# A change to a kernel

A Trainium2 kernel in Tile. Each change is traced through the code before it is run; then its result is given, and at the end why.

## The inputs

From the reference program:

~~~python
D_MODEL = 1024
BATCH = 1
SEQ = 512
DEPTH = 2
CHUNK = 64
MEM_LEN = 256
N_A_LAYERS = DEPTH // 2
N_B_LAYERS = DEPTH - N_A_LAYERS
MEM_HEADS = 4
MEM_HEAD_DIM = 64
MEM_W = MEM_HEADS * MEM_HEAD_DIM
MAIN_W = D_MODEL - MEM_W
CONV_W = MAIN_W
CONV_K = 3
DIFF_HEAD_DIM = 64
DIFF_HEADS = MAIN_W // (2 * DIFF_HEAD_DIM)
DIFF_QK = DIFF_HEADS * DIFF_HEAD_DIM
ROPE_DIM = DIFF_HEAD_DIM // 4
ROPE_THETA = 500000.0
D_FF = 4 * D_MODEL
Q_BLOCK = 128
EPS = 1e-6
SUBLN_EPS = 1e-5
kernel_name = "yoco_shortconv_diffattn_memory_trunk"
_drawn_inputs = setup_inputs
def setup_inputs(seed: int = 0) -> dict:
    key = jax.random.key(seed)
    ks = jax.random.split(key, 24)
    f32 = jnp.float32
    nrm = lambda k, shp, sc: jax.random.normal(k, shp, f32) * sc
    gain = lambda k, shp: 1.0 + 0.02 * jax.random.normal(k, shp, f32)
    return {
        "x": nrm(ks[0], (BATCH, SEQ, D_MODEL), 1.0),
        "mem": nrm(ks[1], (BATCH, MEM_LEN, D_MODEL), 1.0),
        "norm_mix": gain(ks[2], (DEPTH, D_MODEL)),
        "norm_mlp": gain(ks[3], (DEPTH, D_MODEL)),
        "a_w_in": nrm(ks[4], (N_A_LAYERS, D_MODEL, 3 * CONV_W + MEM_W), D_MODEL ** -0.5),
        "a_conv": nrm(ks[5], (N_A_LAYERS, CONV_K, CONV_W), CONV_K ** -0.5),
        "b_w_q": nrm(ks[6], (N_B_LAYERS, D_MODEL, 2 * DIFF_QK + MEM_W), D_MODEL ** -0.5),
        "b_q_norm": gain(ks[7], (N_B_LAYERS, DIFF_HEAD_DIM)),
        "b_lam": nrm(ks[8], (N_B_LAYERS, 4, DIFF_HEAD_DIM), 0.1),
        "b_subln": gain(ks[9], (N_B_LAYERS, 2 * DIFF_HEAD_DIM)),
        "kv_norm": gain(ks[10], (D_MODEL,)),
        "w_kv": nrm(ks[11], (D_MODEL, 2 * DIFF_QK + MAIN_W), D_MODEL ** -0.5),
        "k_norm": gain(ks[12], (DIFF_HEAD_DIM,)),
        "mem_norm": gain(ks[13], (D_MODEL,)),
        "w_mem_kv": nrm(ks[14], (DEPTH, D_MODEL, 2 * MEM_W), D_MODEL ** -0.5),
        "mem_q_norm": gain(ks[15], (DEPTH, MEM_HEAD_DIM)),
        "mem_k_norm": gain(ks[16], (DEPTH, MEM_HEAD_DIM)),
        "w_o": nrm(ks[17], (DEPTH, MAIN_W + MEM_W, D_MODEL), (MAIN_W + MEM_W) ** -0.5),
        "w_up": nrm(ks[18], (DEPTH, D_MODEL, D_FF), D_MODEL ** -0.5),
        "w_down": nrm(ks[19], (DEPTH, D_FF, D_MODEL), 0.5 * D_FF ** -0.5),
    }
def setup_inputs(seed=0):
    import zlib
    import numpy as np
    out = dict(_drawn_inputs(seed))
    spreads = {}
    factors = {'norm_mlp': 4.361,
     'b_q_norm': 8.0,
     'b_subln': 148.742,
     'kv_norm': 6.126,
     'k_norm': 8.0,
     'mem_norm': 8.0,
     'mem_q_norm': 8.0,
     'mem_k_norm': 8.0}
    for name, (base, spread) in spreads.items():
        noise = np.random.default_rng([zlib.crc32(name.encode()), seed]).standard_normal(out[name].shape)
        drawn = base * np.exp(spread * noise) if base else spread * noise
        out[name] = __import__('jax').numpy.asarray(drawn.astype(out[name].dtype))
    for name, factor in factors.items():
        out[name] = (out[name] * factor).astype(out[name].dtype)
    return out
~~~

## The kernel

This version passes the check below. Parts that the changes do not touch are left out, as marked.

~~~python
import heapq
from contextlib import ExitStack
import numpy as np
import concourse.bass as bass
import concourse.tile as tile
from concourse import mybir
from concourse._compat import with_exitstack
F32 = mybir.dt.float32
F32R = mybir.dt.float32r
AF = mybir.ActivationFunctionType
ALU = mybir.AluOpType
AX = mybir.AxisListType
PSUM = bass.MemoryType.PSUM
P = 128
D = 1024
KT = D // P
S = 512
M = 256
NF = 4
CONV = 768
NH = 6
EPS = 1e-6
SUBLN_EPS = 1e-5
HSCALE = 0.125
LAM_INIT = 0.8 - 0.6 * float(np.exp(-0.3 * 1))
MASKED = -1.0e30
SHUF = [i + 8 if i < 8 else i - 8 if i < 16 else i for i in range(32)]
WO_A = (6, 7, 0, 1)
WO_B = (2, 3)
SEG = 4
EARLY = {"qB": 60, "kv": 60, "wo1": 60}
LO_ON_POOL = ("wo1",)
WARM = 9
SUMS, ROOTS, NEXT_ROOT, VT = 6, 8, 3, 3
MEM_PACE = (10, 8, 5)
PACE = (4, 7, 4, 4)
ROOT0 = 2
MEMA = 1
ROPE_INV = (1.0, 0.193922758102417, 0.03760603070259094, 0.00729266507551074, 0.001414213445968926,
            0.00027424818836152554, 5.3182957344688475e-05, 1.0313385246263351e-05)
LAYER_B = ([(0, t) for t in range(6)] + [(1, t) for t in range(5)] + [(2, t) for t in range(4)]
           + [(1, 5), (2, 4), (2, 5)])
WO1 = ([(d, k) for d in range(3) for k in WO_A] + [(d, k) for d in range(3) for k in WO_B]
       + [(d, k) for d in range(3, KT) for k in WO_A + WO_B])
WO2 = ([(d, 4) for d in range(6)] + [(d, 5) for d in range(6)]
       + [(d, 4) for d in range(6, KT)] + [(d, 5) for d in range(6, KT)])
def _unit_list():
    u = []
    u += [("qmA", t, KT) for t in range(2)]
    for m in range(NH):
        if m == MEMA:
            u += [("mkv", 0, t, KT) for t in range(4)]
        u += [("win", CONV + m * P, KT), ("win", 2 * CONV + m * P, KT), ("win", m * P, KT)]
        if m == 3:
            u += [("mkv", 1, t, KT) for t in range(4)]
    u += [("woA", d, KT) for d in range(KT)]
    def mlp(l):
        r = []
        for q in range(NF):
            r += [("up", l, q * KT + f, KT) for f in range(KT)]
            r += [("dn", l, q, d, KT) for d in range(KT)]
        return r
    u += mlp(0)
    u += [("qB", 768 + t * P, KT) for t in range(2)]
    for p, t in LAYER_B:
        if t < 4:
            u += [("qB" if t < 2 else "kv", (t % 2) * 384 + p * P, KT)]
        else:
            u += [("kv", 768 + (2 * p + t - 4) * P, KT)]
    u += [("wo1", i, KT) for i in range(len(WO1) // KT)]
    u += [("wo2", i, KT) for i in range(len(WO2) // KT)]
    u += mlp(1)
    return u
UNITS = _unit_list()
OFFS = [0]
for _u in UNITS:
    OFFS.append(OFFS[-1] + P * P * _u[-1])
def _pack_weights(a_w_in, b_w_q, w_kv, w_mem_kv, w_o, w_up, w_down):
    wall = np.empty(OFFS[-1], np.float32)
    def cols(w, c0):
        return w[:, c0 : c0 + P].reshape(-1, P, P).transpose(1, 0, 2)
    for u, off in zip(UNITS, OFFS):
        kind = u[0]
        if kind == "qmA":
# ... lines 85 to 105 left out
C_MIX0, C_MIX1, C_MLP0, C_MLP1, C_KV, C_MEM = 0, 8, 16, 24, 32, 40
C_CONV = 48
C_QN, C_KN = 66, 68
C_MQ, C_MK = 70, 72
C_SUB = 74
C_LAM = 75
NCST = C_LAM + 256
def _pack_consts(norm_mix, norm_mlp, kv_norm, mem_norm, a_conv, b_q_norm, k_norm, mem_q_norm,
                 mem_k_norm, b_subln, b_lam):
    c = np.zeros((P, NCST), np.float32)
    for c0, g in ((C_MIX0, norm_mix[0]), (C_MIX1, norm_mix[1]), (C_MLP0, norm_mlp[0]),
                  (C_MLP1, norm_mlp[1]), (C_KV, kv_norm), (C_MEM, mem_norm)):
# ... lines 118 to 123 left out
    for c0, g in ((C_QN, b_q_norm[0]), (C_KN, k_norm)):
        c[:, c0] = np.tile(g, 2)
        c[:, c0 + 1] = np.tile(g[partner], 2)
    for l in range(2):
        c[:, C_MQ + l] = np.tile(mem_q_norm[l], 2)
        c[:, C_MK + l] = np.tile(mem_k_norm[l], 2)
# ... lines 130 to 132 left out
def _shape_consts():
# ... lines 134 to 143 left out
    cs = np.zeros((P, 2, S), np.float32)
    cs[:, 0, :] = 1.0
    for b in (0, 64):
        cs[b : b + 8, 0] = cos
        cs[b + 8 : b + 16, 0] = cos
        cs[b : b + 8, 1] = -sin
        cs[b + 8 : b + 16, 1] = sin
    return t, cs
@with_exitstack
def trunk_kernel(ctx: ExitStack, tc: tile.TileContext, xT, memT, wall, cst, shp, csn, out):
    nc = tc.nc
    act, dve, pool, pe = nc.scalar, nc.vector, nc.gpsimd, nc.tensor
    nc.scalar.preload_act_table_set("natural_log_exp_and_others")
    def mk(name, bufs=1, space=None):
        kw = {"space": space} if space is not None else {}
        return ctx.enter_context(tc.tile_pool(name=name, bufs=bufs, **kw))
    cpool = mk("cpool")
    xpool = mk("xpool", 8)
    xspool = mk("xspool")
# ... lines 163 to 165 left out
    mpool = mk("mpool", 4)
    wpool = mk("wpool")
    tpool = mk("tpool")
    spool = mk("spool", 4)
    pg = mk("pg", 3, PSUM)
    pn = mk("pn", 1, PSUM)
    pm_ = mk("pm", 4, PSUM)
    ptr = po = psc = pm_
    halves = []
    first = {}
    for i, u in enumerate(UNITS):
        for h in range((u[-1] + SEG - 1) // SEG):
            first[(i, h)] = len(halves)
            halves.append((i, h))
    st = {"raw": {}, "w": {}, "dma": 0, "prep": 0}
    def dma_to(n, between=()):
        between = list(between)
        while st["dma"] <= min(n, len(UNITS) - 1):
            i = st["dma"]
            kind, nb = UNITS[i][0], UNITS[i][-1]
            r = wpool.tile([P, KT, P], F32, tag="raw", name="raw", bufs=3)
            src = wall[OFFS[i] : OFFS[i] + P * P * nb].rearrange("(p b n) -> p b n", p=P, n=P)
            step = SEG if i < 2 or kind in ("qB", "kv") else nb
            nc.sync.dma_start(out=r[:, :nb, :], in_=src) if step == nb else None
            for b0 in range(0, nb, step):
                rs = r[:, b0 : min(nb, b0 + step), :]
                if step < nb:
                    nc.sync.dma_start(out=rs, in_=src[:, b0 : min(nb, b0 + step), :])
                    for f in between[:2]:
                        f()
                    between = between[2:]
                if kind in ("qB", "kv"):
                    g0 = C_MIX1 if kind == "qB" else C_KV
                    pool.tensor_tensor(
                        out=rs, in0=rs,
                        in1=cs[:, g0 + b0 : g0 + b0 + step].unsqueeze(2).to_broadcast([P, step, P]),
                        op=ALU.mult)
            st["raw"][i] = r
            st["dma"] += 1
    def prep_to(n):
        while st["prep"] <= min(n, len(halves) - 1):
            i, h = halves[st["prep"]]
            with tc.high_priority(offset=EARLY.get(UNITS[i][0], 0)):
                dma_to(i + 1)
                r = st["raw"][i]
                b0, b1 = h * SEG, min(UNITS[i][-1], h * SEG + SEG)
                rs = r[:, b0:b1, :]
                wh = wpool.tile([P, SEG, P], F32R, tag="wh", name="wh", bufs=3)
                wl = wpool.tile([P, SEG, P], F32R, tag="wl", name="wl", bufs=3)
                n_ = b1 - b0
                act.activation(out=wh[:, :n_, :], in_=rs, func=AF.Copy)
                eng = pool if UNITS[i][0] in LO_ON_POOL else dve
                eng.tensor_tensor(out=wl[:, :n_, :], in0=rs, in1=wh[:, :n_, :].bitcast(F32), op=ALU.subtract)
            st["w"][(i, h)] = (wh, wl)
            st["prep"] += 1
    cur = {"u": 0}
    def weights(b):
        i, b = cur["u"] + b // KT, b % KT
        prep_to(first[(i, b // SEG)] + 2)
        wh, wl = st["w"][(i, b // SEG)]
        return wh[:, b % SEG, :], wl[:, b % SEG, :]
    def product(ps, w, src, start=True, stop=True):
        (wh, wl), (xh, xl) = w, src
        pe.matmul(out=ps, lhsT=wh, rhs=xh, start=start, stop=False)
        pe.matmul(out=ps, lhsT=wh, rhs=xl, start=False, stop=False)
        pe.matmul(out=ps, lhsT=wl, rhs=xh, start=False, stop=stop)
    def gemm_pieces(ps, srcs, order=range(KT), step=1):
        u = cur["u"]
        cur["u"] += 1
        for j, b in enumerate(order):
            prep_to(first[(u, b // SEG)] + 2)
            wh, wl = st["w"][(u, b // SEG)]
            product(ps, (wh[:, b % SEG, :], wl[:, b % SEG, :]), srcs[b], j == 0, j == len(order) - 1)
            if j % step == step - 1:
                yield
    def gemm(*a, **k):
        for _ in gemm_pieces(*a, **k):
            pass
    clock = {"now": 0.0, "n": 0}
    tasks = []
    def later(delay, task):
        heapq.heappush(tasks, (clock["now"] + delay, clock["n"], task))
        clock["n"] += 1
    def next_task():
        due, _, task = heapq.heappop(tasks)
        clock["now"] = max(clock["now"], due)
        d = next(task, None)
        if d is not None:
            later(d, task)
    def drive(*units):
        for u in units:
            for _ in u:
                clock["now"] += 1
                while tasks and tasks[0][0] <= clock["now"]:
                    next_task()
    def finish_tasks(done=lambda: False):
        while tasks and not done():
            next_task()
    jobs = []
    def submit(squares, sums):
        jobs.append((squares, sums))
        if len(jobs) == 1:
            later(0, serve())
    def serve():
        while jobs:
            squares, sums = jobs[0]
            parts = squares()
            yield SUMS
            sums(parts)
            jobs.pop(0)
    def gbank():
        return pg.tile([P, S], F32, tag="g", name="g")
    def split(hi, lo, src):
        act.activation(out=hi, in_=src, func=AF.Copy)
        dve.tensor_tensor(out=lo, in0=src, in1=hi.bitcast(F32), op=ALU.subtract)
    cs = cpool.tile([P, NCST], F32, name="cs")
    sh = cpool.tile([P, 128], F32, name="sh")
    onesr = cpool.tile([P, 128], F32R, name="onesr")
    ones_h = cpool.tile([P, 128], F32R, name="ones_h")
    indr = cpool.tile([P, 134], F32R, name="indr")
    er = cpool.tile([64, 512], F32R, name="er")
    y2 = cpool.tile([64, S], F32R, name="y2")
    rope = cpool.tile([P, 2, 2, S], F32, name="rope")
    eps_c = cpool.tile([P, 2], F32, name="eps_c")
    lam_t = cpool.tile([P, 4], F32, name="lam_t")
    sub_g = cpool.tile([P, 1], F32, name="sub_g")
    def load_consts():
        pool.memset(eps_c[:, 0:1], EPS)
        pool.memset(eps_c[:, 1:2], SUBLN_EPS)
        pool.memset(ones_h.bitcast(F32), 1.0 / P)
        pool.memset(indr.bitcast(F32), 0.0)
        pool.memset(indr[0:64, 6:7].bitcast(F32), 1.0 / 64)
        pool.memset(indr[64:128, 7:8].bitcast(F32), 1.0 / 64)
        nc.sync.dma_start(out=cs[:, 0:C_LAM], in_=cst[:, 0:C_LAM])
    def load_shape_consts():
        ind = tpool.tile([64, 512], F32, tag="att", name="ind", bufs=2)
        pool.memset(y2.bitcast(F32), 0.0)
        nc.sync.dma_start(out=sh, in_=shp[:, 0:128])
        nc.sync.dma_start(out=ind, in_=shp[0:64, 128:640])
        act.activation(out=er, in_=ind, func=AF.Copy)
    def head_gains():
        for c0, f in ((C_QN, HSCALE), (C_KN, 1.0), (C_MQ, HSCALE), (C_MK, 1.0)):
            g = cs[:, c0 : c0 + 2]
            act.activation(out=g, in_=g, func=AF.Copy, scale=-0.5 * f)
    def lam_consts():
        nc.sync.dma_start(out=cs[:, C_LAM:], in_=cst[:, C_LAM:])
        for m, c0 in ((0, C_QN), (1, C_KN)):
            nc.sync.dma_start(out=rope[:, m], in_=csn)
            for j in range(2):
                act.activation(out=rope[:, m, j, :], in_=rope[:, m, j, :], func=AF.Copy, scale=cs[:, c0 + j : c0 + j + 1])
        lt = spool.tile([P, 2, 64], F32, tag="lt", name="lt", bufs=1)
        lv = cs[:, C_LAM : C_LAM + 256].rearrange("p (a b d) -> p a b d", a=2, b=2)
        dve.tensor_tensor(out=lt, in0=lv[:, :, 0, :], in1=lv[:, :, 1, :], op=ALU.mult)
        dve.tensor_reduce(out=lam_t[:, 0:2], in_=lt, axis=AX.X, op=ALU.add)
        act.activation(out=lam_t[:, 0:2], in_=lam_t[:, 0:2], func=AF.Exp)
        dve.tensor_tensor(out=lam_t[:, 2:3], in0=lam_t[:, 1:2], in1=lam_t[:, 0:1], op=ALU.subtract)
        dve.tensor_scalar(out=lam_t[:, 2:3], in0=lam_t[:, 2:3], scalar1=-LAM_INIT, scalar2=None, op0=ALU.add)
        dve.tensor_scalar(out=sub_g, in0=cs[:, C_SUB : C_SUB + 1], scalar1=1.0 - LAM_INIT, scalar2=-0.5, op0=ALU.mult, op1=ALU.mult)
    def rsqrt(ms, rows, w, eps, y, tag="r"):
        a = tpool.tile([P, S], F32, tag=tag + "a", name="ra")[:rows, :w]
        y0 = tpool.tile([P, S], F32, tag=tag + "y", name="ry")[:rows, :w]
        act.activation(out=y0, in_=ms, func=AF.Ln, bias=eps_c[:rows, eps : eps + 1])
        act.activation(out=y0, in_=y0, func=AF.Exp, scale=-0.5)
        dve.scalar_tensor_tensor(out=a, in0=ms, scalar=eps_c[:rows, eps : eps + 1], in1=y0, op0=ALU.add, op1=ALU.mult)
        dve.scalar_tensor_tensor(out=a, in0=a, scalar=-0.5, in1=y0, op0=ALU.mult, op1=ALU.mult)
        dve.scalar_tensor_tensor(out=y, in0=a, scalar=1.5, in1=y0, op0=ALU.add, op1=ALU.mult)
    def rsqrt_m2(ms, rows, w, eps, tag="r"):
        a = tpool.tile([P, S], F32, tag=tag + "a", name="ra")[:rows, :w]
        y0 = tpool.tile([P, S], F32, tag=tag + "y", name="ry")[:rows, :w]
        act.activation(out=y0, in_=ms, func=AF.Ln, bias=eps_c[:rows, eps : eps + 1])
        act.activation(out=y0, in_=y0, func=AF.Exp, scale=-0.5)
        act.activation(out=a, in_=y0, func=AF.Square)
        dve.scalar_tensor_tensor(out=a, in0=ms, scalar=eps_c[:rows, eps : eps + 1], in1=a, op0=ALU.add, op1=ALU.mult)
        dve.scalar_tensor_tensor(out=a, in0=a, scalar=-3.0, in1=y0, op0=ALU.add, op1=ALU.mult)
        return a
    def x_tile():
        return xpool.tile([P, S], F32, tag="x", name="x")
    x = [x_tile() for _ in range(KT)]
    nrm = {}
    def norm_tile(k, src, g0, w, hi, lo, squares=True):
        if g0 is None:
            split(hi, lo, src)
        else:
            g = cs[:, g0 + k : g0 + k + 1]
            act.activation(out=hi, in_=src, func=AF.Identity, scale=g)
            dve.scalar_tensor_tensor(out=lo, in0=src, scalar=g, in1=hi.bitcast(F32), op0=ALU.mult, op1=ALU.subtract)
        if squares:
            norm_square(k, src, w)
    def norm_square(k, src, w, eng=None, by=None, tags=("sqf",)):
        def square(out):
            if by is None:
                act.activation(out=out, in_=src, func=AF.Square)
            else:
                by.tensor_tensor(out=out, in0=src, in1=src, op=ALU.mult)
        if k == 0:
            nrm["acc"] = tpool.tile([P, S], F32, tag="vt", name="acc")
            square(nrm["acc"][:, :w])
        else:
            acc = nrm["acc"][:, :w]
            sq = tpool.tile([P, S], F32, tag=tags[k % len(tags)], name="sqf")[:, :w]
            square(sq)
            eng = eng or (dve if k == KT - 1 else pool)
            eng.tensor_tensor(out=acc, in0=acc, in1=sq, op=ALU.add)
    def norm_split(w, acc=None):
        acc = nrm["acc"] if acc is None else acc
        ah = tpool.tile([P, S], F32R, tag="sqh", name="ah")
        al = tpool.tile([P, S], F32R, tag="sql", name="al")
        split(ah[:, :w], al[:, :w], acc[:, :w])
        return ah, al
    def norm_root(parts, w, rstd):
        ah, al = parts
        ss = po.tile([P, S], F32, tag="misc", name="ss")
        pe.matmul(out=ss[:, :w], lhsT=onesr, rhs=ah[:, :w], start=True, stop=False)
        pe.matmul(out=ss[:, :w], lhsT=onesr, rhs=al[:, :w], start=False, stop=True)
        rsqrt(ss[:, :w], P, w, 0, rstd)
    def xs_tiles():
        h = [xspool.tile([P, S], F32R, tag=f"xh{k}", name=f"xh{k}") for k in range(KT)]
        l = [xspool.tile([P, S], F32R, tag=f"xl{k}", name=f"xl{k}") for k in range(KT)]
        return list(zip(h, l))
    def new_rstd():
        return tpool.tile([P, S], F32, tag="rstd", name="rstd")
    class HeadNorm:
        def __init__(self, n, dst, gains, done):
            self.n, self.t, self.qn = n, 0, []
            self.dst, self.gains, self.done = dst, gains, done
        def add(self, src, then=None):
            self.qn.append(src)
            def squares():
                sf = tpool.tile([P, S], F32, tag="sqf", name="sf")
                sh_ = tpool.tile([P, S], F32R, tag="sqh", name="sh_")
                sl = tpool.tile([P, S], F32R, tag="sql", name="sl")
                act.activation(out=sh_, in_=src, func=AF.Square)
                act.activation(out=sf, in_=src, func=AF.Square)
                dve.tensor_tensor(out=sl, in0=sf, in1=sh_.bitcast(F32), op=ALU.subtract)
                if then is not None:
                    then()
                return sh_, sl
            submit(squares, self.sums)
        def sums(self, parts):
            t = self.t
            if t == 0:
                self.ss = pn.tile([P, S], F32, tag="misc", name="hss")
            ind = indr[:, 6 - 2 * t : 6 - 2 * t + 128]
            pe.matmul(out=self.ss, lhsT=ind, rhs=parts[0], start=t == 0, stop=False)
            pe.matmul(out=self.ss, lhsT=ind, rhs=parts[1], start=False, stop=t == self.n - 1)
            self.t += 1
            if self.t == self.n:
                later(0, self.roots())
        def roots(self):
# ... lines 415 to 417 left out
            for t, (qn, d, g) in enumerate(zip(self.qn, self.dst(), self.gains)):
                b = po.tile([P, S], F32, tag="misc", name="bc")
# ... lines 420 to 427 left out
    def qn_tile(layer):
        if layer == 0:
            return qpool.tile([P, S], F32, tag="q", name="qp")
        return xpool.tile([P, S], F32, tag="x", name="qp")
    def qkv_pair():
        return (qpool.tile([P, S], F32R, tag="q", name="qh"), qpool.tile([P, S], F32R, tag="q", name="ql"))
    def mkv_pair():
        return (mpool.tile([P, S], F32R, tag="m", name="mh"), mpool.tile([P, S], F32R, tag="m", name="ml"))
    def mem_queries(hn, srcs, rstd, layer):
        def one(t):
            ps = gbank()
            yield from gemm_pieces(ps, srcs)
            qn = qn_tile(layer)
            dve.tensor_tensor(out=qn, in0=ps, in1=rstd, op=ALU.mult)
            hn.add(qn)
        return [one(t) for t in range(2)]
    def mem_keys(hn, msrc, mrstd):
        ps = gbank()
        for t in range(2):
            yield from gemm_pieces(ps[:, t * M : (t + 1) * M], msrc, step=2)
        kn = qn_tile(0)
        mb = mrstd.unsqueeze(1).to_broadcast([P, 2, M])
        dve.tensor_tensor(out=kn.rearrange("p (t m) -> p t m", t=2), in0=ps.rearrange("p (t m) -> p t m", t=2), in1=mb, op=ALU.mult)
        hn.add(kn)
    def transposed(vt, blocks, dst):
        yield VT
        vp = po.tile([P, S], F32, tag="misc", name="vp")
        for a, b in blocks:
            pe.transpose(out=vp[:, a : a + P], in_=vt[:, b : b + P], identity=sh)
        split(dst[0], dst[1], vp)
    def mem_values(dst, msrc, mrstd):
        ps = gbank()
        for t in range(2):
            yield from gemm_pieces(ps[:, t * M : (t + 1) * M], msrc, step=2)
        mb = mrstd.unsqueeze(1).to_broadcast([P, 2, M])
        vt = tpool.tile([P, S], F32, tag="vt", name="vt")
        dve.tensor_tensor(out=vt.rearrange("p (t m) -> p t m", t=2), in0=ps.rearrange("p (t m) -> p t m", t=2), in1=mb, op=ALU.mult)
        later(0, transposed(vt, [((j * 2 + t) * P, t * M + j * P) for j in range(2) for t in range(2)], dst))
    def mem_attention(mq, mkk, mv, mixer, pace):
        def rest(T, hp, pr_):
            yield pace[1]
            th = ptpool.tile([P, 4, M], F32R, tag="p1h", name="mth")
            tl = ptpool.tile([P, 4, M], F32R, tag="p1l", name="mtl")
            for il in range(2):
                tp = ptr.tile([P, 4, P], F32, tag="misc", name="mtp")
# ... lines 473 to 477 left out
            ov = po.tile([P, 2, M], F32, tag="misc", name="mov")
# ... lines 479 to 489 left out
        for T in range(2):
            for hp in range(2):
                sc = [psc.tile([P, 2, M], F32, tag="misc", name="msc") for _ in range(2)]
                for il in range(2):
                    i = 2 * T + il
                    for h in range(2):
# ... lines 496 to 498 left out
                        o_ = sc[h][:, il, :]
                        pe.matmul(out=o_, lhsT=qh, rhs=kh, start=True, stop=False)
                        pe.matmul(out=o_, lhsT=qh, rhs=kl, start=False, stop=False)
                        pe.matmul(out=o_, lhsT=ql, rhs=kh, start=False, stop=True)
                nb = spool.tile([P, 4], F32, tag="nb", name="nb")
                sm = spool.tile([P, 4], F32, tag="sm", name="sm")
                for h in range(2):
                    dve.tensor_reduce(out=nb[:, 2 * h : 2 * h + 2], in_=sc[h], axis=AX.X, op=ALU.max, negate=True)
                pr_ = tpool.tile([P, 4, M], F32, tag="att", name="mp", bufs=2)
                for c in range(4):
# ... lines 509 to 514 left out
    def subln(ob, mx, c):
        w = c.stop - c.start
        def squares():
            sf = tpool.tile([P, S], F32, tag="saf", name="saf")
            sh_ = tpool.tile([P, S], F32R, tag="sqh", name="sah")
            sl = tpool.tile([P, S], F32R, tag="sql", name="sal")
            act.activation(out=sh_[:, :w], in_=ob[:, c], func=AF.Square)
            act.activation(out=sf[:, :w], in_=ob[:, c], func=AF.Square)
            dve.tensor_tensor(out=sl[:, :w], in0=sf[:, :w], in1=sh_[:, :w].bitcast(F32), op=ALU.subtract)
            return sh_, sl
        def sums(parts):
            ss = po.tile([P, S], F32, tag="misc", name="oss")
            pe.matmul(out=ss[:, :w], lhsT=ones_h, rhs=parts[0][:, :w], start=True, stop=False)
            pe.matmul(out=ss[:, :w], lhsT=ones_h, rhs=parts[1][:, :w], start=False, stop=True)
            y = rsqrt_m2(ss[:, :w], P, w, 1, tag="s")
            dve.scalar_tensor_tensor(out=ob[:, c], in0=ob[:, c], scalar=sub_g, in1=y, op0=ALU.mult, op1=ALU.mult)
            split(mx[0][:, c], mx[1][:, c], ob[:, c])
            out_done.add((id(mx), c.stop))
        submit(squares, sums)
    out_done = set()
    def diff_attention(p, qk, vv, mixer, done):
        obs, pts = {}, {}
        def rest(h, i, pm):
# ... lines 538 to 540 left out
            if i == 0:
                obs[h] = tpool.tile([P, S], F32, tag="ob", name="ob")
                mixer[2 * p + h] = hid_pair() if p < 2 else qkv_pair()
            if il == 0:
                th = ptpool.tile([P, nj, M], F32R, tag=f"p{T}h", name="th")
                tl = ptpool.tile([P, nj, M], F32R, tag=f"p{T}l", name="tl")
                pool.memset(th[:, nj - 1, 0:P].bitcast(F32), 0.0)
                pool.memset(tl[:, nj - 1, 0:P].bitcast(F32), 0.0)
                pts[T] = th, tl
            th, tl = pts[T]
            ob = obs[h]
            tp = ptr.tile([P, 4, P], F32, tag="misc", name="tp")
            for j in range(i + 1):
                pe.transpose(out=tp[:, j, :], in_=pm[:, 0, j * P : (j + 1) * P], identity=sh)
            tk = slice(il * P, (il + 1) * P)
            split(th[:, 0 : i + 1, tk], tl[:, 0 : i + 1, tk], tp[:, 0 : i + 1, :])
# ... lines 557 to 562 left out
            o = po.tile([P, M], F32, tag="misc", name="o")
# ... lines 564 to 574 left out
        for h in range(2):
            for i in range(4):
# ... lines 577 to 579 left out
                sc = [psc.tile([P, 2, M] if i < 2 else [P, S], F32, tag="misc", name="sc") for _ in range(1 if i < 2 else 2)]
                for m in range(2):
# ... lines 582 to 584 left out
                    pe.matmul(out=o_, lhsT=qh, rhs=kh, start=True, stop=False)
                    pe.matmul(out=o_, lhsT=qh, rhs=kl, start=False, stop=False)
                    pe.matmul(out=o_, lhsT=ql, rhs=kh, start=False, stop=True)
                nb = spool.tile([P, 2], F32, tag="nb", name="dnb")
                sm = spool.tile([P, 2], F32, tag="sm", name="dsm")
                if i < 2:
                    dve.memset(sc[0][0:64, :, n - 64 : n], MASKED)
                    dve.tensor_reduce(out=nb, in_=sc[0][:, :, 0:n], axis=AX.X, op=ALU.max, negate=True)
                    sm_ = [sc[0][:, m, 0:n] for m in range(2)]
                else:
                    sm_ = [t_[:, 0:n] for t_ in sc]
                    for m in range(2):
                        dve.memset(sc[m][0:64, n - 64 : n], MASKED)
                        dve.tensor_reduce(out=nb[:, m : m + 1], in_=sm_[m], axis=AX.X, op=ALU.max, negate=True)
                pm = tpool.tile([P, 2, S], F32, tag="att", name="pm", bufs=2)
                for m in range(2):
                    act.activation(out=pm[:, m, 0:n], in_=sm_[m], func=AF.Exp,
                                   bias=nb[:, m : m + 1], accum_out=sm[:, m : m + 1])
                dve.reciprocal(out=sm, in_=sm)
                dve.tensor_tensor(out=sm[:, 1:2], in0=sm[:, 1:2], in1=lam_t[:, 2:3], op=ALU.mult)
                act.activation(out=pm[:, 0, 0:n], in_=pm[:, 0, 0:n], func=AF.Copy, scale=sm[:, 0:1])
                dve.scalar_tensor_tensor(out=pm[:, 0, 0:n], in0=pm[:, 1, 0:n], scalar=sm[:, 1:2], in1=pm[:, 0, 0:n],
                                         op0=ALU.mult, op1=ALU.add)
                later(0, rest(h, i, pm))
                yield PACE[0] if i < 2 else PACE[3]
        done()
    def hid_pair():
        return (hpool.tile([P, S], F32R, tag="hh", name="hh"), hpool.tile([P, S], F32R, tag="hl", name="hl"))
    def mlp(l, xs, xs_next):
        rstd = new_rstd()
        parts = norm_split(S)
        for q in range(NF):
            hid = []
            for f in range(KT):
                ps = gbank()
                gemm(ps, xs)
                if q == 0 and f == 0:
                    norm_root(parts, S, rstd)
                v = qpool.tile([P, S], F32, tag="q", name="v")
                a = qpool.tile([P, S], F32, tag="q", name="a")
                hh, hl = hid_pair()
                dve.scalar_tensor_tensor(out=v, in0=ps, scalar=0.0, in1=rstd, op0=ALU.max, op1=ALU.mult)
                act.activation(out=hh, in_=v, func=AF.Square)
                act.activation(out=a, in_=v, func=AF.Square)
                dve.tensor_tensor(out=hl, in0=a, in1=hh.bitcast(F32), op=ALU.subtract)
                hid.append((hh, hl))
            for d in range(KT):
                ps = gbank()
                gemm(ps, hid)
                dve.tensor_tensor(out=x[d], in0=x[d], in1=ps, op=ALU.add)
                if q == NF - 1:
                    if xs_next is None:
                        nc.sync.dma_start(out=out[d * P : (d + 1) * P, :], in_=x[d])
                    else:
                        norm_tile(d, x[d], None, S, xs_next[d][0], xs_next[d][1])
    wu = pn.tile([P, S], F32, tag="misc", name="wu")
    wr = tpool.tile([P, S], F32R, tag="sqh", name="wr")
    pool.memset(onesr.bitcast(F32), 1.0 / D)
    pool.memset(wr.bitcast(F32), 0.0)
    for _ in range(WARM):
        pe.matmul(out=wu, lhsT=onesr, rhs=wr, start=True, stop=True)
    load_consts()
    dma_to(1, [lambda k=k: nc.sync.dma_start(out=x[k], in_=xT[k * P : (k + 1) * P, :]) for k in range(KT)])
    dma_to(2)
    load_shape_consts()
    mraw = [qpool.tile([P, 2, M], F32, tag="q", name="mraw") for _ in range(4)]
    for k2 in range(4):
        nc.sync.dma_start(out=mraw[k2], in_=memT[k2 * 2 * P : (k2 + 1) * 2 * P, :].rearrange("(k p) m -> p k m", p=P))
    xs = xs_tiles()
    for k in range(KT):
        norm_tile(k, x[k], C_MIX0, S, xs[k][0], xs[k][1], squares=False)
    for k in range(KT):
        norm_square(k, x[k], S, eng=dve, by=pool if k < 5 else None, tags=("sqf", "saf", "ob", "rp"))
    mixer = [hid_pair() for _ in range(KT)]
    rstd = new_rstd()
    parts = norm_split(S)
    head_gains()
    msrc = []
    for k2 in range(4):
        mh = qpool.tile([P, 2, M], F32R, tag="q", name="mxh")
        ml = qpool.tile([P, 2, M], F32R, tag="q", name="mxl")
        for kk in range(2):
            msrc.append((mh[:, kk, :], ml[:, kk, :]))
    mq, mkk, mvA = [], [], []
    state = set()
    def attend_A():
        later(0, mem_attention(mq, mkk[0], mvA[0], mixer, MEM_PACE))
    def dst_A():
        mq.extend(qkv_pair() for _ in range(2))
        mkk.append(mkv_pair())
        return mq + mkk
    hn = HeadNorm(3, dst_A, (C_MQ, C_MQ, C_MK), attend_A)
# ... lines 677 to 679 left out
    for _ in range(3):
# ... lines 681 to 686 left out
    def conv_unit(m):
        psc_ = psc.tile([P, S], F32, tag="misc", name="gsc") if m == 0 else gbank()
        yield from gemm_pieces(psc_, xs)
        ct = qn_tile(0)
        dve.tensor_tensor(out=ct, in0=psc_, in1=rstd, op=ALU.mult)
        psh = psc.tile([P, S], F32, tag="misc", name="gsc") if m == 0 else gbank()
        yield from gemm_pieces(psh, xs)
        u = qn_tile(0)
        dve.tensor_tensor(out=u, in0=psh, in1=rstd, op=ALU.mult)
        pool.tensor_tensor(out=u, in0=u, in1=ct, op=ALU.mult)
        w0, w1, w2 = (cs[:, C_CONV + j * 6 + m : C_CONV + j * 6 + m + 1] for j in range(3))
        act.activation(out=ct, in_=u, func=AF.Identity, scale=w2)
        dve.scalar_tensor_tensor(out=ct[:, 1:], in0=u[:, : S - 1], scalar=w1, in1=ct[:, 1:], op0=ALU.mult, op1=ALU.add)
        dve.scalar_tensor_tensor(out=ct[:, 2:], in0=u[:, : S - 2], scalar=w0, in1=ct[:, 2:], op0=ALU.mult, op1=ALU.add)
        psb = gbank()
        yield from gemm_pieces(psb, xs)
        dve.tensor_tensor(out=u, in0=psb, in1=rstd, op=ALU.mult)
        dve.tensor_tensor(out=u, in0=u, in1=ct, op=ALU.mult)
        split(mixer[m][0], mixer[m][1], u)
    c0 = conv_unit(0)
    for _ in range(ROOT0):
        next(c0)
    norm_root(parts, S, rstd)
    drive(q0, q1)
    mrstd = tpool.tile([P, M], F32, tag="mrstd", name="mrstd")
    def mem_norm():
        for k in range(KT):
            norm_tile(k, mraw[k // 2][:, k % 2, :], C_MEM, M, *msrc[k])
        return norm_split(M)
    submit(mem_norm, lambda parts: norm_root(parts, M, mrstd))
    mvA.append(mkv_pair())
    drive(c0, mem_keys(hn, msrc, mrstd), mem_values(mvA[0], msrc, mrstd), conv_unit(1), conv_unit(2), conv_unit(3))
    mkkB, mvB = mkv_pair(), mkv_pair()
    hn = HeadNorm(1, lambda: [mkkB], (C_MK + 1,), lambda: None)
    drive(mem_keys(hn, msrc, mrstd), mem_values(mvB, msrc, mrstd), conv_unit(4), conv_unit(5))
    finish_tasks()
    xs = xs_tiles()
    for d in range(KT):
        ps = gbank()
        gemm(ps, mixer, order=[6, 7, 0, 1, 2, 3, 4, 5])
        dve.tensor_tensor(out=x[d], in0=x[d], in1=ps, op=ALU.add)
        norm_tile(d, x[d], C_MLP0, S, xs[d][0], xs[d][1])
    lam_consts()
    xs_next = xs_tiles()
    mlp(0, xs, xs_next)
    xs = xs_next
    rstd = new_rstd()
    parts = norm_split(S)
    mixer = {k: hid_pair() for k in (6, 7)}
    mq = [qkv_pair() for _ in range(2)]
    hn = HeadNorm(2, lambda: mq, (C_MQ + 1,) * 2,
                  lambda: later(0, mem_attention(mq, mkkB, mvB, mixer, MEM_PACE)))
    q0, q1 = mem_queries(hn, xs, rstd, 1)
    for _ in range(KT):
        next(q0)
    norm_root(parts, S, rstd)
    drive(q0, q1)
    pairs = [{"v": [None, None]} for _ in range(NH // 2)]
    busy = [False]
    ready = []
    def attend(p=None):
        if p is not None:
            ready.append(p)
        if ready and not busy[0]:
            busy[0] = True
            p = ready.pop(0)
            def done():
                busy[0] = False
                attend()
            later(0, diff_attention(p, pairs[p]["qk"], pairs[p]["v"], mixer, done))
    def pair_norm(p):
        def dst():
            pairs[p]["qk"] = [hid_pair() if p == 0 or (p == 2 and t < 2) else qkv_pair() for t in range(4)]
            return pairs[p]["qk"]
        return HeadNorm(4, dst, (None,) * 4, lambda: attend(p))
    def qk_unit(p, t):
# ... lines 763 to 765 left out
        ps = gbank()
# ... lines 767 to 769 left out
        def rotate():
            t2 = tpool.tile([P, S], F32, tag="rp", name="rp")
            dve.stream_shuffle(t2, qn, SHUF)
            pool.tensor_tensor(out=t2, in0=t2, in1=rope[:, t // 2, 1, :], op=ALU.mult)
            pool.tensor_tensor(out=qn, in0=qn, in1=rope[:, t // 2, 0, :], op=ALU.mult)
            pool.tensor_tensor(out=qn, in0=qn, in1=t2, op=ALU.add)
        c["hn"].add(qn, rotate)
    def v_unit(p, h):
        ps = gbank()
        yield from gemm_pieces(ps, xs)
        vt = tpool.tile([P, S], F32, tag="vt", name="vt")
        dve.tensor_tensor(out=vt, in0=ps, in1=rstd, op=ALU.mult)
        def store():
            v2 = mkv_pair() if p == 2 else qkv_pair()
            yield from transposed(vt, [(j * P, j * P) for j in range(4)], v2)
            pairs[p]["v"][h] = v2
        later(0, store())
    def wo1():
        ps = {}
        for n, (d, k) in enumerate(WO1):
# ... lines 790 to 798 left out
            yield
        cur["u"] += len(WO1) // KT
    def done_tiles():
        mem = {(6, S), (7, S)}
        return mem | {(k, c) for k in mixer for (i_, c) in out_done if i_ == id(mixer[k])}
    drive(*[qk_unit(p, t) if t < 4 else v_unit(p, t - 4) for p, t in LAYER_B], wo1())
    x_new = xs_tiles()
    banks = [None] * KT
    def wo2(n, cols):
        d, k = WO2[n]
        (wh, wl), (mh, ml) = weights(n), mixer[k]
        for c, (w_, x_) in enumerate(((wh, mh), (wl, mh), (wh, ml))):
            pe.matmul(out=banks[d][:, cols], lhsT=w_, rhs=x_[:, cols],
                      start=k == 4 and c == 0, stop=k == 5 and c == 2 and cols.stop == S)
    n = 0
    for d0, d1 in ((0, 6), (6, 8)):
        r = range(d1 - d0)
        finish_tasks(lambda: (4, S) in done_tiles())
        for d in range(d0, d1):
            banks[d] = po.tile([P, S], F32, tag="misc", name="gw") if 3 <= d < 6 else gbank()
            wo2(n, slice(0, S))
            n += 1
        finish_tasks(lambda: (5, M) in done_tiles())
        for i in r:
            wo2(n + i, slice(0, M))
        finish_tasks()
        for i in r:
            d = d0 + i
            wo2(n + i, slice(M, S))
            dve.tensor_tensor(out=x[d], in0=x[d], in1=banks[d], op=ALU.add)
            norm_tile(d, x[d], C_MLP1, S, x_new[d][0], x_new[d][1])
        n += d1 - d0
    cur["u"] += len(WO2) // KT
    mlp(1, x_new, None)
_OUT = ((D, S), "float32")
def kernel(x, mem, norm_mix, norm_mlp, a_w_in, a_conv, b_w_q, b_q_norm, b_lam, b_subln,
           kv_norm, w_kv, k_norm, mem_norm, w_mem_kv, mem_q_norm, mem_k_norm,
# ... lines 836 to 839 left out
    from concourse.bass_utils import run_bass_kernel_spmd as _run
    f = lambda a: np.asarray(a)
    shp, csn = _shape_consts()
    data = {
        "xT": np.ascontiguousarray(f(x)[0].T),
        "memT": np.ascontiguousarray(f(mem)[0].T),
        "wall": _pack_weights(f(a_w_in), f(b_w_q), f(w_kv), f(w_mem_kv), f(w_o), f(w_up), f(w_down)),
        "cst": _pack_consts(f(norm_mix), f(norm_mlp), f(kv_norm), f(mem_norm), f(a_conv), f(b_q_norm),
                            f(k_norm), f(mem_q_norm), f(mem_k_norm), f(b_subln), f(b_lam)),
        "shp": shp,
        "csn": csn,
    }
    nc = _bacc.Bacc("TRN2", target_bir_lowering=False, num_devices=1)
    arrays, args = {}, []
    for name, a in data.items():
        arrays[f"in_{name}_dram"] = a
        args.append(nc.dram_tensor(f"in_{name}_dram", a.shape, _mybir.dt.from_np(a.dtype), kind="ExternalInput").ap())
    args.append(nc.dram_tensor("out_0_dram", _OUT[0], _mybir.dt.from_np(np.dtype(_OUT[1])), kind="ExternalOutput").ap())
# ... lines 858 to 863 left out
~~~

## The check

Each version is built for the chip and then run in the instruction-level simulator with its race detector on. The run must end, and the outputs must be finite and agree with the reference within bounds. A version can fail by a data race, a semaphore race, a deadlock, NaN or inf, wrong values, a read of memory that it has not written, or a refusal by the build. The simulator fills memory that was never written with NaN and refuses most reads of bytes that still belong to an earlier tile. Tile gives a tile its slot at its first write; tiles of one tag take their slots in the order in which the code first writes them, while other ready work may be reordered; a deadlock over slots is found when the kernel is built.

## Change 1, to the kernel above

~~~diff
--- before.py
+++ after.py
@@ -28,14 +28,15 @@
 WO_A = (6, 7, 0, 1)
 WO_B = (2, 3)
 SEG = 4
-EARLY = {"qB": 60, "kv": 60, "wo1": 60}
+EARLY = {"side": 0}
 LO_ON_POOL = ("wo1",)
 WARM = 9
-SUMS, ROOTS, NEXT_ROOT, VT = 6, 8, 3, 3
+AHEAD = 3
+SUMS, ROOTS, NEXT_ROOT, VT = 5, 8, 3, 3
 MEM_PACE = (10, 8, 5)
 PACE = (4, 7, 4, 4)
 ROOT0 = 2
-MEMA = 1
+MEMA, MEMB = 2, 5
 ROPE_INV = (1.0, 0.193922758102417, 0.03760603070259094, 0.00729266507551074, 0.001414213445968926,
             0.00027424818836152554, 5.3182957344688475e-05, 1.0313385246263351e-05)
 LAYER_B = ([(0, t) for t in range(6)] + [(1, t) for t in range(5)] + [(2, t) for t in range(4)]
@@ -50,9 +51,9 @@
     for m in range(NH):
         if m == MEMA:
             u += [("mkv", 0, t, KT) for t in range(4)]
+        if m == MEMB:
+            u += [("mkv", 1, t, KT) for t in range(4)]
         u += [("win", CONV + m * P, KT), ("win", 2 * CONV + m * P, KT), ("win", m * P, KT)]
-        if m == 3:
-            u += [("mkv", 1, t, KT) for t in range(4)]
     u += [("woA", d, KT) for d in range(KT)]
     def mlp(l):
         r = []
@@ -171,12 +172,11 @@
     pn = mk("pn", 1, PSUM)
     pm_ = mk("pm", 4, PSUM)
     ptr = po = psc = pm_
-    halves = []
-    first = {}
-    for i, u in enumerate(UNITS):
-        for h in range((u[-1] + SEG - 1) // SEG):
-            first[(i, h)] = len(halves)
-            halves.append((i, h))
+    halves = [(i, h) for i, u in enumerate(UNITS) for h in range((u[-1] + SEG - 1) // SEG)]
+    side = next(i for i, u in enumerate(UNITS) if u[:2] == ("up", 1))
+    j = halves.index((side, 0))
+    halves[j : j + 4] = [(side, 0), (side + 1, 0), (side, 1), (side + 1, 1)]
+    first = {h: n for n, h in enumerate(halves)}
     st = {"raw": {}, "w": {}, "dma": 0, "prep": 0}
     def dma_to(n, between=()):
         between = list(between)
@@ -205,13 +205,13 @@
     def prep_to(n):
         while st["prep"] <= min(n, len(halves) - 1):
             i, h = halves[st["prep"]]
-            with tc.high_priority(offset=EARLY.get(UNITS[i][0], 0)):
+            with tc.high_priority(offset=EARLY["side"] if i in (side, side + 1) else EARLY.get(UNITS[i][0], 0)):
                 dma_to(i + 1)
                 r = st["raw"][i]
                 b0, b1 = h * SEG, min(UNITS[i][-1], h * SEG + SEG)
                 rs = r[:, b0:b1, :]
-                wh = wpool.tile([P, SEG, P], F32R, tag="wh", name="wh", bufs=3)
-                wl = wpool.tile([P, SEG, P], F32R, tag="wl", name="wl", bufs=3)
+                wh = wpool.tile([P, SEG, P], F32R, tag="wh", name="wh", bufs=4)
+                wl = wpool.tile([P, SEG, P], F32R, tag="wl", name="wl", bufs=4)
                 n_ = b1 - b0
                 act.activation(out=wh[:, :n_, :], in_=rs, func=AF.Copy)
                 eng = pool if UNITS[i][0] in LO_ON_POOL else dve
@@ -221,7 +221,7 @@
     cur = {"u": 0}
     def weights(b):
         i, b = cur["u"] + b // KT, b % KT
-        prep_to(first[(i, b // SEG)] + 2)
+        prep_to(first[(i, b // SEG)] + AHEAD)
         wh, wl = st["w"][(i, b // SEG)]
         return wh[:, b % SEG, :], wl[:, b % SEG, :]
     def product(ps, w, src, start=True, stop=True):
@@ -233,7 +233,7 @@
         u = cur["u"]
         cur["u"] += 1
         for j, b in enumerate(order):
-            prep_to(first[(u, b // SEG)] + 2)
+            prep_to(first[(u, b // SEG)] + AHEAD)
             wh, wl = st["w"][(u, b // SEG)]
             product(ps, (wh[:, b % SEG, :], wl[:, b % SEG, :]), srcs[b], j == 0, j == len(order) - 1)
             if j % step == step - 1:
@@ -278,10 +278,9 @@
     def split(hi, lo, src):
         act.activation(out=hi, in_=src, func=AF.Copy)
         dve.tensor_tensor(out=lo, in0=src, in1=hi.bitcast(F32), op=ALU.subtract)
-    cs = cpool.tile([P, NCST], F32, name="cs")
+    cs = cpool.tile([P, C_LAM], F32, name="cs")
     sh = cpool.tile([P, 128], F32, name="sh")
     onesr = cpool.tile([P, 128], F32R, name="onesr")
-    ones_h = cpool.tile([P, 128], F32R, name="ones_h")
     indr = cpool.tile([P, 134], F32R, name="indr")
     er = cpool.tile([64, 512], F32R, name="er")
     y2 = cpool.tile([64, S], F32R, name="y2")
@@ -291,12 +290,11 @@
     sub_g = cpool.tile([P, 1], F32, name="sub_g")
     def load_consts():
         pool.memset(eps_c[:, 0:1], EPS)
-        pool.memset(eps_c[:, 1:2], SUBLN_EPS)
-        pool.memset(ones_h.bitcast(F32), 1.0 / P)
+        pool.memset(eps_c[:, 1:2], SUBLN_EPS * P / D)
         pool.memset(indr.bitcast(F32), 0.0)
         pool.memset(indr[0:64, 6:7].bitcast(F32), 1.0 / 64)
         pool.memset(indr[64:128, 7:8].bitcast(F32), 1.0 / 64)
-        nc.sync.dma_start(out=cs[:, 0:C_LAM], in_=cst[:, 0:C_LAM])
+        nc.sync.dma_start(out=cs, in_=cst[:, 0:C_LAM])
     def load_shape_consts():
         ind = tpool.tile([64, 512], F32, tag="att", name="ind", bufs=2)
         pool.memset(y2.bitcast(F32), 0.0)
@@ -308,19 +306,20 @@
             g = cs[:, c0 : c0 + 2]
             act.activation(out=g, in_=g, func=AF.Copy, scale=-0.5 * f)
     def lam_consts():
-        nc.sync.dma_start(out=cs[:, C_LAM:], in_=cst[:, C_LAM:])
+        lt = tpool.tile([P, S], F32, tag="ob", name="lt")
+        nc.sync.dma_start(out=lt[:, 0:256], in_=cst[:, C_LAM:])
         for m, c0 in ((0, C_QN), (1, C_KN)):
             nc.sync.dma_start(out=rope[:, m], in_=csn)
             for j in range(2):
                 act.activation(out=rope[:, m, j, :], in_=rope[:, m, j, :], func=AF.Copy, scale=cs[:, c0 + j : c0 + j + 1])
-        lt = spool.tile([P, 2, 64], F32, tag="lt", name="lt", bufs=1)
-        lv = cs[:, C_LAM : C_LAM + 256].rearrange("p (a b d) -> p a b d", a=2, b=2)
-        dve.tensor_tensor(out=lt, in0=lv[:, :, 0, :], in1=lv[:, :, 1, :], op=ALU.mult)
-        dve.tensor_reduce(out=lam_t[:, 0:2], in_=lt, axis=AX.X, op=ALU.add)
+        lv = lt[:, 0:256].rearrange("p (a b d) -> p a b d", a=2, b=2)
+        lp = lt[:, 256:384].rearrange("p (a d) -> p a d", a=2)
+        dve.tensor_tensor(out=lp, in0=lv[:, :, 0, :], in1=lv[:, :, 1, :], op=ALU.mult)
+        dve.tensor_reduce(out=lam_t[:, 0:2], in_=lp, axis=AX.X, op=ALU.add)
         act.activation(out=lam_t[:, 0:2], in_=lam_t[:, 0:2], func=AF.Exp)
         dve.tensor_tensor(out=lam_t[:, 2:3], in0=lam_t[:, 1:2], in1=lam_t[:, 0:1], op=ALU.subtract)
         dve.tensor_scalar(out=lam_t[:, 2:3], in0=lam_t[:, 2:3], scalar1=-LAM_INIT, scalar2=None, op0=ALU.add)
-        dve.tensor_scalar(out=sub_g, in0=cs[:, C_SUB : C_SUB + 1], scalar1=1.0 - LAM_INIT, scalar2=-0.5, op0=ALU.mult, op1=ALU.mult)
+        dve.tensor_scalar(out=sub_g, in0=cs[:, C_SUB : C_SUB + 1], scalar1=(1.0 - LAM_INIT) * (P / D) ** 0.5, scalar2=-0.5, op0=ALU.mult, op1=ALU.mult)
     def rsqrt(ms, rows, w, eps, y, tag="r"):
         a = tpool.tile([P, S], F32, tag=tag + "a", name="ra")[:rows, :w]
         y0 = tpool.tile([P, S], F32, tag=tag + "y", name="ry")[:rows, :w]
@@ -524,8 +523,8 @@
             return sh_, sl
         def sums(parts):
             ss = po.tile([P, S], F32, tag="misc", name="oss")
-            pe.matmul(out=ss[:, :w], lhsT=ones_h, rhs=parts[0][:, :w], start=True, stop=False)
-            pe.matmul(out=ss[:, :w], lhsT=ones_h, rhs=parts[1][:, :w], start=False, stop=True)
+            pe.matmul(out=ss[:, :w], lhsT=onesr, rhs=parts[0][:, :w], start=True, stop=False)
+            pe.matmul(out=ss[:, :w], lhsT=onesr, rhs=parts[1][:, :w], start=False, stop=True)
             y = rsqrt_m2(ss[:, :w], P, w, 1, tag="s")
             dve.scalar_tensor_tensor(out=ob[:, c], in0=ob[:, c], scalar=sub_g, in1=y, op0=ALU.mult, op1=ALU.mult)
             split(mx[0][:, c], mx[1][:, c], ob[:, c])
@@ -612,13 +611,25 @@
         return (hpool.tile([P, S], F32R, tag="hh", name="hh"), hpool.tile([P, S], F32R, tag="hl", name="hl"))
     def mlp(l, xs, xs_next):
         rstd = new_rstd()
-        parts = norm_split(S)
+        parts = norm_split(S) if l == 0 else None
         for q in range(NF):
             hid = []
+            ahead = {}
             for f in range(KT):
-                ps = gbank()
-                gemm(ps, xs)
+                if f in ahead:
+                    ps = ahead[f]
+                elif cur["u"] == side:
+                    ps, ahead[1] = gbank(), gbank()
+                    for _ in zip(gemm_pieces(ps, xs), gemm_pieces(ahead[1], xs)):
+                        pass
+                else:
+                    ps = gbank()
+                    gemm(ps, xs)
                 if q == 0 and f == 0:
+                    if parts is None:
+                        for d in range(KT):
+                            norm_square(d, x[d], S, tags=("sqf", "saf", "ob", "rp"))
+                        parts = norm_split(S)
                     norm_root(parts, S, rstd)
                 v = qpool.tile([P, S], F32, tag="q", name="v")
                 a = qpool.tile([P, S], F32, tag="q", name="a")
@@ -713,12 +724,17 @@
         for k in range(KT):
             norm_tile(k, mraw[k // 2][:, k % 2, :], C_MEM, M, *msrc[k])
         return norm_split(M)
+    mvA.append(mkv_pair())
+    mkkB, mvB = mkv_pair(), mkv_pair()
+    hnB = HeadNorm(1, lambda: [mkkB], (C_MK + 1,), lambda: None)
+    drive(c0)
     submit(mem_norm, lambda parts: norm_root(parts, M, mrstd))
-    mvA.append(mkv_pair())
-    drive(c0, mem_keys(hn, msrc, mrstd), mem_values(mvA[0], msrc, mrstd), conv_unit(1), conv_unit(2), conv_unit(3))
-    mkkB, mvB = mkv_pair(), mkv_pair()
-    hn = HeadNorm(1, lambda: [mkkB], (C_MK + 1,), lambda: None)
-    drive(mem_keys(hn, msrc, mrstd), mem_values(mvB, msrc, mrstd), conv_unit(4), conv_unit(5))
+    for m in range(1, NH):
+        if m == MEMA:
+            drive(mem_keys(hn, msrc, mrstd), mem_values(mvA[0], msrc, mrstd))
+        if m == MEMB:
+            drive(mem_keys(hnB, msrc, mrstd), mem_values(mvB, msrc, mrstd))
+        drive(conv_unit(m))
     finish_tasks()
     xs = xs_tiles()
     for d in range(KT):
@@ -826,7 +842,7 @@
             d = d0 + i
             wo2(n + i, slice(M, S))
             dve.tensor_tensor(out=x[d], in0=x[d], in1=banks[d], op=ALU.add)
-            norm_tile(d, x[d], C_MLP1, S, x_new[d][0], x_new[d][1])
+            norm_tile(d, x[d], C_MLP1, S, x_new[d][0], x_new[d][1], squares=False)
         n += d1 - d0
     cur["u"] += len(WO2) // KT
     mlp(1, x_new, None)
~~~

### Trace

1. Hunks in order.
- Constants: `EARLY` holds only `"side": 0`; `AHEAD = 3`; `SUMS` 5; `MEMA, MEMB = 2, 5`.
- `_unit_list`: memory units of layer 0 before conv 2, of layer 1 before conv 5.
- `halves`/`first`: four halves of the first two `("up", 1)` units interleaved.
- `prep_to`: priority offset; `wh`/`wl` bufs 3 to 4. `weights`, `gemm_pieces`: lookahead 3.
- `cs` shrinks to 75 columns; `ones_h` removed; `eps_c[:, 1]` scaled; `lt` moves to tag "ob"; `sub_g` rescaled; `subln` uses `onesr`.
- `mlp`: paired first products for layer 1, squares moved inside.
- Driver order of conv and memory units; `squares=False` in the `wo2` loop.

2. Unit order against consumption. The list is now qmA x2, win x3 (m=0), win x3 (m=1), mkv0 x4, win m=2,3,4, mkv1 x4, win m=5. The driver runs `drive(c0)`, then m=1 conv, m=2 `mem_keys`+`mem_values` (four units) then conv, ..., m=5 the B keys and values then conv. `cur["u"]` advances once per `gemm_pieces`, so each product meets its own unit. `_pack_weights` is partly left out, but its visible loop walks `zip(UNITS, OFFS)`, so it follows the list.

3. Is `mrstd` written before `mem_keys` reads it? `submit(mem_norm, ...)` now follows `drive(c0)`. Both query jobs were submitted in `drive(q0, q1)`; c0 has 24-2 = 22 ticks left, enough for the two query jobs at 5 ticks each. The memory job then starts on tick 1 of conv 1: `mem_norm` writes `msrc`, and about 5 ticks later `norm_root(parts, M, mrstd)` is emitted. Conv 1 has 24 ticks, so both writes precede the keys' reads.

4. Is `mvA` ready for attention A? After the keys come 8 ticks of values (`step=2`), then `yield VT` = 3: `transposed` writes `mvA` near tick 11 after the keys. The key job needs 5 ticks of SUMS before `roots` even begins (its body is left out, with constants 8 and 3), and attention starts after that and waits further before its value product. `mvA[0]` exists already as an entry of the list: `mvA.append(mkv_pair())` stands before. The printed paces place the write first.

5. Tag "m" has 4 slots; A's keys and values fill them, and `mkkB`, `mvB` need them back. Calling `mkv_pair()` early takes nothing, since a slot is given at the first write. Convs 2, 3 and 4 give 72 ticks before the B keys. Even if A's attention finished later, its instructions depend on no B tile, so the B writes merely wait. `hnB` takes its `pn` bank only inside `sums` at t == 0, after hn's third sum.

6. Tag "q" (its pool line is left out). `mraw` now stays through c0. Order: 4 mraw, two query tiles, c0's `ct`,`u`, then the 8 `msrc` tiles. Each pair of `norm_tile` calls on `mraw[k2]` needs two new tiles and frees one. Before, c0's two tiles mingled with the same `msrc` writes; now they can end first, needing no `msrc`. Later, `msrc` + two queries + the key + the two `mq` pairs + conv tiles is the old set with `msrc` living longer. Earlier q tiles do wait on later ones in the printed lines (`mraw` on `msrc`, `ct` on `u`); that the slots are enough for this is likely.

7. `wh`/`wl` with four slots. In straight order, use of half n preps n+3, whose slot is n-1's, already past its matmuls. In `woA` the order [6,7,0,...] starts on half n+1, so n+4 is called while half n is still to be read: five tiles, four slots. Is it a cycle? The matmuls of b=0..3 read half n, already written, and need nothing from n+4; the write of n+4 waits and other ready work goes on. The old code had the same overrun by one (4 on 3), and the reason it closes is the missing back edge.

8. `wo2`, halves w0..w3. For d 0..5, entries 6..11 use w1 and w2 and then return to w1 in the second column pass. At n=11, prep reaches w5 = (side+1,0), whose slot is w1's. The second-pass matmuls need w1, `mixer[5]` and banks, never w5. At n=12..15 prep reaches w6 = (side,1), needing w2, free after the last pass.

9. `raw`, three slots. Prepping (side,0) loads side+1; (side+1,0) loads side+2 into the slot of side-1, whose halves all come earlier. (side,1) loads nothing. (side+2,0) loads side+3 into side's slot, last read by (side,1), earlier in the list. (side+3,0) loads side+4 into side+1's slot, read last by (side+1,1). All in order.

10. Paired products. At q=0, f=0 of layer 1, `cur["u"]` equals `side`: `wo2` adds 2 units and "up",1 follows. First trip: generator 1 takes u=side, b=0, preps j+3; generator 2 takes u=side+1, preps j+4, whose slot is j's; generator 1's b=1..3 on j do not need j+4. At b=4, halves j+2 and j+3 prep j+5 and j+6, waiting on j+1 and j+2. Last trip: both have done b=7 with `stop` before their eighth yield; `zip`'s ninth call ends generator 1 only, nothing lost. `cur["u"]` = side+2, f=1 takes `ahead[1]`, f=2 is the ordinary path.

11. Banks: tag "g" has 3. Two hold f=0 and f=1 until rstd; banks[6], banks[7] were released by the x adds. The root sum uses tag "misc" in the other pool. Each accumulation has its own tile and so its own bank; the Trainium skill says that of two groups open in one bank and quadrant that both use `first_mm` (start=True, as here), the second's start clears the first group's bits, which separate banks avoid.

12. Moved squares. `norm_square(d, x[d], S, tags=...)` reads x after the `wo2` adds and before the first down product adds into x, which is traced later and therefore ordered. k=0 writes the whole "vt" accumulator; "sqf", "saf", "ob", "rp" have earlier users finished by `finish_tasks()`. Adds run on GpSimd and, for k=7, VectorE, all SBUF. `parts` is set before `norm_root`. Layer 0 still gets its sum from `norm_tile` with squares, and the `squares=False` call leaves no stale use.

13. `subln` arithmetic. `onesr` is 1/1024, so ss = ms/8. The epsilon becomes SUBLN_EPS/8, so the argument is (ms+eps)/8 and the root is sqrt(8) too large. `sub_g` carries (128/1024)**0.5, cancelling it. In `rsqrt_m2`, (ms+eps)*y0*y0 - 3 is unchanged under this scaling. Other uses of `ones_h`, or of epsilon index 1 in `roots`, could only be in left-out lines; nothing is concluded from them.

14. `lt` in "ob": the DMA writes columns 0:256 from a 331-75 = 256 wide source; `lp` uses 256:384, written before its reduction. `C_SUB` = 74 lies within 75 columns of `cs`. Slot users: startup squares, `lt`, `obs`, then the moved squares of layer 1, without a loop.

15. Space: +2 KiB each for `wh` and `wl`; -1 KiB for `cs`, -512 B for `ones_h`, -512 B for the old `lt`. Net about +2 KiB per partition; the total cannot be formed because pool lines are left out. Offset 0 was already the default of `high_priority`.

16. No printed line gives a fault. The riskiest new access is the paired product's early prep of j+4 to j+6 on four slots; it closes because `prep_to` feeds only later units, so the waiting reads never depend on those writes. What remains open is the unseen space total and left-out uses. The forecast is a pass.

Verdict before the run: it passes the check (chance of passing: 83 in 100).

### Result

The version passed the check.

## Why change 1 passed

A near version read memory that it had not written, or went out of bounds:

~~~text
RuntimeError: Attempt to read data for sbuf tensor mxh_243 (id: 77) accessed memory that's uninitialized
~~~

From that version to this one (the hunks that bear on the fault; 10 others are left out):

~~~diff
--- before.py
+++ after.py
@@ -29,12 +29,13 @@
 WO_B = (2, 3)
 SEG = 4
-EARLY = {"qB": 60, "kv": 60, "wo1": 60}
+EARLY = {"side": 0}
 LO_ON_POOL = ("wo1",)
 WARM = 9
+AHEAD = 3
 SUMS, ROOTS, NEXT_ROOT, VT = 5, 8, 3, 3
 MEM_PACE = (10, 8, 5)
 PACE = (4, 7, 4, 4)
 ROOT0 = 2
-MEMA, MEMB = 1, 4
+MEMA, MEMB = 2, 5
 ROPE_INV = (1.0, 0.193922758102417, 0.03760603070259094, 0.00729266507551074, 0.001414213445968926,
             0.00027424818836152554, 5.3182957344688475e-05, 1.0313385246263351e-05)
~~~

The easiest place to break is the order in which `msrc` is written and read. The change moves `submit(mem_norm, ...)` behind `drive(c0)`, and `submit` only queues: `later(0, serve())` emits nothing until `drive` runs `next_task()`. `drive` takes a unit's next piece first and serves tasks after it.

The near version has `MEMA, MEMB = 1, 4`. There `drive(mem_keys(...))` comes straight after `submit`. With `step=2`, its first piece emits the products of b=0 and b=1, which read `msrc[0]` and `msrc[1]`, before any task can run. `mem_norm` has written nothing, so the read meets an unwritten `mxh` tile. The message names `mxh_243` as uninitialized; that the reader is this product is likely, since the message names no instruction.

With `MEMA, MEMB = 2, 5`, `drive(conv_unit(1))` stands between. Its first tick runs `mem_norm`, the sums follow 5 ticks later, and 24 ticks pass before `mem_keys` starts. The old kernel was protected by submitting before `c0`, which still had 22 ticks.

The deciding rule comes from the code's emission order and the checker's refusal to read unwritten memory.

On a chip. No chip run of this version is shown, and a pass in the simulator leaves that open.

The trace in hindsight. The forecast was right. Step 3 decided it: the memory job starts on tick 1 of conv 1, ahead of the keys. Step 16 ranked the paired product as riskiest, but the near run failed at the moved `submit`; it does not test the paired product.

Step 8, "At n=11, prep reaches w5": n=8 already lies in w2, so `AHEAD` reaches w5 there; the conclusion stands. Step 15, "Offset 0 was already the default of `high_priority`": the printed 0 is the default of `EARLY.get`; for qB, kv and wo1 the offset fell from 60 to 0.

Step 4 leaned on the left-out `roots`, step 6 on a left-out pool line, and steps 13 and 15 left doubts about unseen uses and space. The pass settles these for the build and the simulator.

To carry over. When a queued producer is moved next to its reader, count the driver ticks between the `submit` and the reader's first piece; this `drive` emits a piece before it serves any task, so zero ticks, with no `finish_tasks()` between, means a read of unwritten tiles.
